# A change to a kernel

A Trainium2 kernel in Tile. Each change is traced through the code before it is run; then its result is given, and at the end why.

## The inputs

From the reference program:

~~~python
D_MODEL = 2048
BATCH = 1
SEQ = 256
DEPTH = 1
N_META = 16
HEAD_DIM = 64
RWKV_HEADS = 16
RWKV_WIDTH = RWKV_HEADS * HEAD_DIM
FOX_HEADS = 16
FOX_WIDTH = FOX_HEADS * HEAD_DIM
DECAY_LORA = 96
AAA_LORA = 96
GATE_LORA = 256
D_FF = -(-8 * D_MODEL // (3 * 256)) * 256
Q_BLOCK = 128
RMS_EPS = 1e-6
GN_EPS = 64e-5
ATTN_SCALE = HEAD_DIM ** -0.5
RWKV_SPLITS = (RWKV_WIDTH, 2 * RWKV_WIDTH, 3 * RWKV_WIDTH,
               3 * RWKV_WIDTH + DECAY_LORA, 3 * RWKV_WIDTH + DECAY_LORA + AAA_LORA)
RWKV_COLS = 3 * RWKV_WIDTH + DECAY_LORA + AAA_LORA + GATE_LORA
FOX_SPLITS = (FOX_WIDTH, 2 * FOX_WIDTH, 3 * FOX_WIDTH)
FOX_COLS = 3 * FOX_WIDTH + FOX_HEADS
N_IN = RWKV_COLS + FOX_COLS + 2 * D_MODEL
kernel_name = 'hybrid_rwkv7_fox_meta_gated_block'
F32 = jnp.float32
_drawn_inputs = setup_inputs
def setup_inputs(seed: int = 0) -> dict:
    key = jax.random.key(seed)
    ks = jax.random.split(key, 24)
    nrm = lambda k, shape, scale: jax.random.normal(k, shape, F32) * scale
    Dp = DEPTH
    return {
        'x': nrm(ks[0], (BATCH, SEQ, D_MODEL), 1.0),
        'meta_tokens': nrm(ks[1], (N_META, D_MODEL), 1.0),
        'norm1_g': 1.0 + nrm(ks[2], (Dp, D_MODEL), 0.05),
        'w_in': nrm(ks[3], (Dp, D_MODEL, N_IN), D_MODEL ** -0.5),
        'rwkv_mu': jax.random.uniform(ks[4], (Dp, RWKV_COLS), F32, 0.0, 1.0),
        'rwkv_w0': jax.random.uniform(ks[5], (Dp, RWKV_WIDTH), F32, -5.0, -1.0),
        'rwkv_w2': nrm(ks[6], (Dp, DECAY_LORA, RWKV_WIDTH), 0.5 * DECAY_LORA ** -0.5),
        'rwkv_a0': nrm(ks[7], (Dp, RWKV_WIDTH), 0.1),
        'rwkv_a2': nrm(ks[8], (Dp, AAA_LORA, RWKV_WIDTH), 0.5 * AAA_LORA ** -0.5),
        'rwkv_g2': nrm(ks[9], (Dp, GATE_LORA, RWKV_WIDTH), GATE_LORA ** -0.5),
        'rwkv_k_k': 0.85 + nrm(ks[10], (Dp, RWKV_WIDTH), 0.05),
        'rwkv_k_a': 1.0 + nrm(ks[11], (Dp, RWKV_WIDTH), 0.05),
        'rwkv_r_k': nrm(ks[12], (Dp, RWKV_HEADS, HEAD_DIM), 0.1),
        'rwkv_gn_w': 1.0 + nrm(ks[13], (Dp, RWKV_WIDTH), 0.05),
        'rwkv_gn_b': nrm(ks[14], (Dp, RWKV_WIDTH), 0.01),
        'fox_q_norm_g': 1.0 + nrm(ks[15], (Dp, HEAD_DIM), 0.05),
        'fox_k_norm_g': 1.0 + nrm(ks[16], (Dp, HEAD_DIM), 0.05),
        'fox_f_bias': jax.random.uniform(ks[17], (Dp, FOX_HEADS), F32, 1.0, 4.0),
        'w_branch_a': nrm(ks[18], (Dp, RWKV_WIDTH, D_MODEL), RWKV_WIDTH ** -0.5),
        'w_branch_b': nrm(ks[19], (Dp, FOX_WIDTH, D_MODEL), FOX_WIDTH ** -0.5),
        'w_o': nrm(ks[20], (Dp, D_MODEL, D_MODEL), D_MODEL ** -0.5),
        'norm2_g': 1.0 + nrm(ks[21], (Dp, D_MODEL), 0.05),
        'w_gate_up': nrm(ks[22], (Dp, D_MODEL, 2 * D_FF), D_MODEL ** -0.5),
        'w_down': nrm(ks[23], (Dp, D_FF, D_MODEL), D_FF ** -0.5),
    }
def setup_inputs(seed=0):
    import zlib
    import numpy as np
    out = dict(_drawn_inputs(seed))
    spreads = {}
    factors = {'rwkv_w2': 6.449,
     'rwkv_a0': 4.238,
     'rwkv_k_k': 21.54,
     'rwkv_k_a': 3.464,
     'rwkv_gn_w': 3.502,
     'rwkv_gn_b': 28.693,
     'fox_q_norm_g': 7.979,
     'fox_k_norm_g': 5.95}
    for name, (base, spread) in spreads.items():
        noise = np.random.default_rng([zlib.crc32(name.encode()), seed]).standard_normal(out[name].shape)
        drawn = base * np.exp(spread * noise) if base else spread * noise
        out[name] = __import__('jax').numpy.asarray(drawn.astype(out[name].dtype))
    for name, factor in factors.items():
        out[name] = (out[name] * factor).astype(out[name].dtype)
    return out
~~~

## The kernel

This version passes the check below. Parts that the changes do not touch are left out, as marked.

~~~python
import math
from contextlib import ExitStack
import concourse.bass as bass
import concourse.tile as tile
from concourse import mybir
from concourse._compat import with_exitstack
from concourse.masks import make_identity
F32 = mybir.dt.float32
F32R = mybir.dt.float32r
I32 = mybir.dt.int32
AF = mybir.ActivationFunctionType
ALU = mybir.AluOpType
# ... lines 13 to 15 left out
P = 128
D = 2048
NMETA = 16
T = 256
L = NMETA + T
HD = 64
MR = HD + NMETA
W = 1024
DFF = 5632
RMS_EPS = 1e-6
GN_EPS = 64e-5
KAPPA = math.exp(-0.5)
NEG = -1.0e30
R1, R2 = 0.703952253, 2.38924456
ROOT = 0.375 * R1
KT = D // P
C_FOX = 3520
C_FL = 6592
C_GATE = 6608
COLS = {}
NCOL = 0
for _n, _k in (("n1", 16), ("mu", 24), ("mu_w", 1), ("mu_a", 1), ("mu_g", 2), ("w0", 8), ("a0", 8), ("k_k", 8),
               ("k_a", 8), ("r_k", 8), ("gn_w", 8), ("gn_b", 8), ("q_g", 1), ("k_g", 1), ("n2", 16)):
    COLS[_n] = NCOL
    NCOL += _k
NLO = 464
RAWB = 4
WB = 4
ZB = 6
MB = 4
EB = 8
GATEB = 3
PSM = 4
WCOLS = 4 * L
PLACE = (0, 16, 24)
APART = (1, 32, 32)
PLACE_T = (8, 16)
# ... lines 53 to 64 stand in the diff
LANE = 24000
GAP = 250
HOLD = 3500
LERP = 2800
BIAS = 30000
STEP = 1000
NORM = 6500
SUMS = 3500
X_V = 1900
X_SC = 1600
X_EXP = 1100
X_DIV = 2600
X_PT = 2000
X_PT0 = 4400
Y_SQ = 1400
N_SUM = 2000
N_FIRST = 1800
N_ROOT = 3600
Y_KK = 2900
Y_DECAY = 1400
Y_AB = 6000
Y_MAT = 2900
Y_NEXT = 5200
Y_BONUS = 1200
Y_TRBK = 1400
Y_TRV = 1100
Y_TR0 = 1600
Y_RHS = 1400
Y_U = 1400
Y_XT = 1400
Y_QT = 1200
Y_GN = 1400
FORGET = 14000
SCALES = 2500
@with_exitstack
def hybrid_block(ctx, tc, A, out, dbg=None):
# ... lines 101 to 107 left out
    cp = ctx.enter_context(tc.tile_pool(name="cp", bufs=1))
    wp = ctx.enter_context(tc.tile_pool(name="wp", bufs=1))
    psm = ctx.enter_context(tc.tile_pool(name="psm", bufs=PSM, space=PSUM))
    psa = ctx.enter_context(tc.tile_pool(name="psa", bufs=8 - PSM, space=PSUM))
    dp = ctx.enter_context(tc.tile_pool(name="dp", bufs=1, space=DRAM))
# ... lines 113 to 126 left out
    for h in range(2):
        rows = slice(h * HD, (h + 1) * HD)
        nc.gpsimd.memset(bsum[rows, h:h + 1], 1.0)
        nc.gpsimd.memset(mup[rows, :], 1.0)
        for i, op in enumerate((ALU.is_gt, ALU.is_ge)):
            v = mup[rows, i * HD:(i + 1) * HD]
            nc.gpsimd.affine_select(out=v, in_=v, compare_op=op, fill=0.0, base=0,
                                    pattern=[[1, HD]], channel_multiplier=-1)
    for h in range(2):
        nc.gpsimd.tensor_copy(bones[:, h * HD:(h + 1) * HD], bsum[:, h:h + 1].to_broadcast([P, HD]))
# ... lines 137 to 149 left out
    nc.gpsimd.tensor_copy(allones, ones.to_broadcast([P, P]))
    xp_pool = tc.tile_pool(name="xp", bufs=1, reuse_waits="tile")
    xp = xp_pool.__enter__()
    xhl = xp.tile([P, KT, 2, L], F32R, tag="xhl", name="xhl")
# ... lines 154 to 156 left out
    lo_pool = tc.tile_pool(name="lo", bufs=1, reuse_waits="tile")
    lo = lo_pool.__enter__()
    y_pool = tc.tile_pool(name="yp", bufs=1, side="right", reuse_waits="tile")
    yp = y_pool.__enter__()
    ya = yp.tile([P, 8, T], F32, tag="ya", name="ya")
    yb = yp.tile([P, 8, T], F32, tag="yb", name="yb")
    fx_pool = tc.tile_pool(name="fx", bufs=1, side="right", reuse_waits="tile")
    fx = fx_pool.__enter__()
    rw_pool = tc.tile_pool(name="rw", bufs=1, side="right", reuse_waits="tile")
    rw = rw_pool.__enter__()
# ... lines 167 to 191 left out
    raw0 = wp.tile([P, 1024], F32, tag="raw", name="raw", bufs=RAWB)
# ... lines 193 to 203 left out
    def xsplit(i, m):
# ... lines 205 to 207 left out
        nc.vector.scalar_tensor_tensor(xl[:, k, :], src, sc, xh[:, k, :].bitcast(F32),
                                       op0=ALU.mult, op1=ALU.subtract)
    def squares(i):
        if i == 0:
            for m, src in enumerate((x0[:, :L], xs[0][:, 1, :])):
# ... lines 213 to 215 left out
        nc.vector.tensor_tensor(xsum, xsum, xs[i], op=ALU.add)
    def rsqrt_steps(pool, y, x, shape, tag):
        t = shape if pool is None else pool.tile(shape, F32, tag=tag, name=tag)
        nc.vector.tensor_scalar(y.bitcast(I32), x.bitcast(I32), -0.5, 1595932665.0, op0=ALU.mult, op1=ALU.add)
        nc.vector.tensor_tensor(t, y, y, op=ALU.mult)
        nc.vector.scalar_tensor_tensor(t, x, -1.0, t, op0=ALU.mult, op1=ALU.mult)
        nc.vector.scalar_tensor_tensor(y, t, R2, y, op0=ALU.add, op1=ALU.mult)
# ... lines 223 to 225 left out
        nc.vector.scalar_tensor_tensor(t, t, 10.0 / 3.0, t, op0=ALU.add, op1=ALU.mult)
        nc.vector.tensor_scalar(t, t, ROOT, 5.0 * ROOT, op0=ALU.mult, op1=ALU.add)
        nc.vector.tensor_tensor(y, t, y, op=ALU.mult)
        yield STEP
    def rsqrt_small(*args):
        for _ in rsqrt_steps(*args):
            pass
    def rstd1():
        parts = [et(f"{n}1").bitcast(F32R) for n in ("xqh", "xql")]
        split(*parts, xsum)
        def back():
# ... lines 237 to 240 left out
            nc.vector.tensor_scalar(ms, ps, 1.0 / D, RMS_EPS, op0=ALU.mult, op1=ALU.add)
# ... lines 242 to 246 left out
    order.__enter__()
# ... lines 248 to 252 left out
    def wload(parts, n, between=None, lay=None):
        raw = wp.tile([P, 1024], F32, tag="raw", name="raw", bufs=RAWB)
        wh = wp.tile([P, WCOLS], F32R, tag="wh", name="wh", bufs=WB)
        wl = wp.tile([P, WCOLS], F32R, tag="wl", name="wl", bufs=WB)
        if lay is not None:
            (_, _, shape, ((_, src),)), = parts
            odd, *first = lay
            nc.sync.dma_start(raw.rearrange("p (k c) -> p k c", c=shape[1]), src)
            if odd is None:
                rr = raw.rearrange("p (r c) -> p r c", c=T)
                th, tl = (t.rearrange("p (r c) -> p r c", c=L)[:, :, s:s + T] for t, s in zip((wh, wl), first))
            else:
                rr = raw.rearrange("p (j q c) -> p q j c", q=2, c=shape[1])
                th, tl = ((t if odd else t[:, s:s + 1024]).rearrange("p (q e) -> p q e", q=2)
                          [:, :, odd and s:(odd and s) + 512].rearrange("p q (j c) -> p q j c", c=shape[1])
                          for t, s in zip((wh, wl), first))
            nc.scalar.activation(th, rr, AF.Copy)
            nc.vector.tensor_tensor(tl, rr, th.bitcast(F32), op=ALU.subtract)
            return [(th, tl)]
        res = []
        for prow, c0, shape, srcs in parts:
# ... lines 274 to 277 left out
            kw = {f"d{i}": d for i, d in enumerate(shape)}
            def v(t):
                return t[:prow, c0:c0 + size].rearrange(f"p ({names}) -> p {names}", **kw)
            for sel, src in srcs:
                nc.sync.dma_start(v(raw)[sel], src)
            if between is not None:
                between(len(res))
            cs_ = slice(c0, c0 + size)
            nc.scalar.activation(wh[:prow, cs_], raw[:prow, cs_], AF.Copy)
            nc.vector.tensor_tensor(wl[:prow, cs_], raw[:prow, cs_], wh[:prow, cs_].bitcast(F32), op=ALU.subtract)
# ... lines 288 to 292 left out
    def mm3(ps, wh, wl, ah, al, first, last):
        nc.tensor.matmul(ps, wh, ah, start=first, stop=False)
        nc.tensor.matmul(ps, wh, al, start=False, stop=False)
        nc.tensor.matmul(ps, wl, ah, start=False, stop=last)
# ... lines 297 to 301 left out
    def stage(st):
        try:
            step = next(st[1]) or HOP
# ... lines 305 to 307 left out
        step, st[2] = step if isinstance(step, tuple) else (step, None)
        st[0] = clock[0] + step
# ... lines 310 to 315 left out
    def slot(ns):
# ... lines 317 to 320 left out
        group = []
        for st in due:
            if st[2] and st[2][0] == "fox":
# ... lines 324 to 326 left out
                group = [c for c in mate if c[0] <= clock[0]] + [st]
            else:
                group = [st]
                if st[2]:
                    group += [c for c in due if c[2] and c[2][0] == "fox" and st[2][1] + c[2][1] <= 8 - PSM][:1]
            break
        if group:
            clock[2] = 0.0
            for st in group:
                stage(st)
            clock[1] = clock[0] + max(GAP, MIX * clock[2])
    def finish_job():
        if pending:
            pending.pop()()
    def run(jobs):
        for load, mul in jobs:
            w = load()
            finish_job()
            pending.append(lambda w=w, mul=mul: mul(w))
    def drain():
        finish_job()
        while streams:
            stage(min(streams, key=lambda st: st[0]))
    def mm2(ps, wh, wl, act, first, last):
        if last:
            nc.tensor.matmul(ps[:, :T], wl, act[:, 0, :], start=False, stop=False)
        nc.tensor.matmul(ps.rearrange("p (a t) -> p a t", a=2), wh, act, start=first, stop=last)
        if not last:
            nc.tensor.matmul(ps[:, :T], wl, act[:, 0, :], start=False, stop=False)
    def halves(dst, ps):
        nc.scalar.activation(dst, ps[:, :T], AF.Copy)
        nc.vector.tensor_tensor(dst, dst, ps[:, T:], op=ALU.add)
    def cm_jobs(wap, nk, act, n0, n, post, alloc=main_ps, name="cm", two=True, lay=PLACE):
        box = []
        cols = wap.shape[1]
        nm, kb = cols // P, 1024 // cols
        def mk(q):
            def load():
                return wload([(P, 0, [kb, cols], [((ALL,), kblock(wap[q * kb * P:(q + 1) * kb * P, :]))])], 1024,
                             lay=lay)
            def mul(w):
                (wh, wl), = w
                if q == 0:
                    box.extend(alloc(f"{name}_{m}") for m in range(nm))
                for m in range(nm):
                    ms = slice(m * P, (m + 1) * P)
                    for k in range(kb):
                        kt = q * kb + k
                        a = act[:, kt, :, n0:n0 + n]
                        if n == T and two:
                            mm2(box[m], wh[:, k % 2, k // 2, ms], wl[:, k % 2, k // 2, ms], a, kt == 0, kt == nk - 1)
                        else:
                            mm3(box[m][:, :n], wh[:, k % 2, k // 2, ms], wl[:, k % 2, k // 2, ms], a[:, 0], a[:, 1],
                                kt == 0, kt == nk - 1)
                        slot(3 * n / 2.4)
                if q == nk // kb - 1:
                    post(box)
            return load, mul
        return [mk(q) for q in range(nk // kb)]
    def lerp(ps, rows, mucol, dst, full, later=None):
        z = zt_("z")
        d = zt_("zd")
        if full:
            nc.gpsimd.memset(z[:rows, 0:1], 0.0)
            nc.vector.tensor_tensor(z[:rows, 1:1 + L], ps[:rows, :L], rsb[:rows], op=ALU.mult)
            pr, cu, n = z[:rows, 0:L], z[:rows, 1:1 + L], L
        else:
            nc.vector.tensor_tensor(z[:rows, 0:T + 2], ps[:rows, :T + 2], rsb[:rows, NMETA - 2:], op=ALU.mult)
            pr, cu, n = z[:rows, 1:T + 1], z[:rows, 2:T + 2], T
        if later is None:
            nc.vector.tensor_tensor(d[:rows, :n], pr, cu, op=ALU.subtract)
        else:
            nc.gpsimd.tensor_tensor(d[:rows, :n], pr, cu, op=ALU.subtract)
        def finish():
            nc.vector.scalar_tensor_tensor(dst, d[:rows, :n], mucol, cu, op0=ALU.mult, op1=ALU.add)
            if later is not None:
# ... lines 403 to 405 left out
        if later is None:
# ... lines 407 to 409 left out
    def split(hi, lo_, src):
        nc.scalar.activation(hi, src, AF.Copy)
        nc.vector.tensor_tensor(lo_, src, hi.bitcast(F32), op=ALU.subtract)
# ... lines 413 to 424 left out
    def lora_jobs():
        box = []
        def mk(q):
            def load():
                raw = raw0 if q == 0 else wp.tile([P, 1024], F32, tag="raw", name="raw", bufs=RAWB)
                wh = wp.tile([P, WCOLS], F32R, tag="wh", name="wh", bufs=WB)
                wl = wp.tile([P, WCOLS], F32R, tag="wl", name="wl", bufs=WB)
                if q > 0:
                    nc.sync.dma_start(raw[:, :2 * NLO], A["lora"][q])
                if 0 < q < 7:
                    xload(q + 1)
                for k in range(2):
                    cs = slice(k * NLO, (k + 1) * NLO)
                    if q == 0 and k == 0:
                        nc.vector.tensor_copy(wh[:, cs], raw[:, cs])
                    xsplit(q, k)
                    if q > 0 or k > 0:
                        nc.scalar.activation(wh[:, cs], raw[:, cs], AF.Copy)
                    nc.vector.tensor_tensor(wl[:, cs], raw[:, cs], wh[:, cs].bitcast(F32), op=ALU.subtract)
# ... lines 444 to 447 left out
            def mul(w):
                if q == 0:
                    box.extend((main_ps if i < 2 else aux_ps)(f"lo{i}") for i in range(4))
                pw, pa, pg0, pg1 = box[:4]
                wh, wl = w
                outs = ((pw, 0, 96, 0, L), (pa, 96, 112, 0, L), (pg0, 208, P, 14, T + 2), (pg1, 208 + P, P, 14, T + 2))
                for k in range(2):
                    kt = q * 2 + k
                    if q == 0:
                        for i, (w_, x_) in enumerate(((wh, xh), (wh, xl), (wl, xh))):
                            for ps, c0, m, n0, n in outs:
                                nc.tensor.matmul(ps[:m, :n], w_[:, k, c0:c0 + m], x_[:, kt, n0:n0 + n],
                                                 start=kt == 0 and i == 0, stop=False)
                        continue
                    for ps, c0, m, n0, n in outs:
                        mm3(ps[:m, :n], wh[:, k, c0:c0 + m], wl[:, k, c0:c0 + m],
                            xh[:, kt, n0:n0 + n], xl[:, kt, n0:n0 + n], False, kt == KT - 1)
                if q == 6:
                    box.append(rstd1())
                if q == 7:
                    for i, rows in enumerate((96, 112)):
                        z = zt_(f"p{i}")
                        nc.scalar.activation(z[:rows, :L], box[i][:rows, :L], AF.Copy)
                        box[i] = z
                    spawn(token_scales(*box), SCALES)
            return load, mul
# ... lines 474 to 480 left out
    def lora_post(pw, pa, pg0, pg1):
# ... lines 482 to 484 left out
        split(twh, twl, tw[:96, :L])
        ad = zt_("ad")
        lerp(pa, 96, vc("mu_a")[:96], ad[:96, :L], True)
        split(adh, adl, ad[:96, :L])
        nc.vector.tensor_tensor(fl[flr, :], pa[flr, :L], rsb[flr], op=ALU.mult)
        nc.vector.tensor_scalar(fl[flr, :], fl[flr, :], vc("mu_a")[flr], None, op0=ALU.add)
        for i, pg in enumerate((pg0, pg1)):
# ... lines 492 to 494 left out
            split(sgh[:, i, :], sgl[:, i, :], sg[:, :T])
    def forget_gate():
# ... lines 497 to 501 left out
        nc.vector.scalar_tensor_tensor(fa[flr, :L], fl[flr, :], 0.0, fa[flr, :L], op0=ALU.min, op1=ALU.subtract)
        nc.vector.tensor_tensor_scan(fc[flr, :], ones[flr, 0:1].to_broadcast([16, L]),
                                     fa[flr, :L], 0.0, op0=ALU.mult, op1=ALU.add)
# ... lines 505 to 526 left out
        ps = aux_ps(name)
# ... lines 528 to 532 left out
    def head_norms(xs, root, dst, floor, name):
        parts = []
        for m in range(2):
            hi, lo_ = (zt_(f"{n}{name}{m}")[:, :L].bitcast(F32R) for n in ("nh", "nl"))
            split(hi, lo_, xs[m])
# ... lines 538 to 540 left out
        for m in range(2):
            ps = aux_ps(f"{name}{m}")[:, :L]
            for i, part in enumerate(parts[m]):
# ... lines 544 to 557 left out
        for m in range(2):
            nc.vector.tensor_tensor(xs[m], xs[m], zs[m], op=ALU.mult)
            nc.vector.scalar_tensor_tensor(ys[m], xs[m], -3.0, ys[m], op0=ALU.add, op1=ALU.mult)
            nc.vector.scalar_tensor_tensor(dst[:, m, :], ys[m], -0.5, dst[:, m, :], op0=ALU.mult, op1=ALU.mult)
    def rwkv_jobs(g):
        c0 = g * 256
        box = {"done": []}
        for nm in ("k", "v", "r"):
            box[nm] = et(f"{nm}{g}")
        jobs = []
        def post(nm, off, full):
            def f(pss):
                for m in range(2):
                    mc = vc("mu", off // P + g * 2 + m)
                    dst = box[nm]
                    lerp(pss[m], P, mc, dst[:, m, :] if full else dst[:, m, :T], full, box["done"])
            return f
        for nm, off, full in (("k", 1024, True), ("v", 2048, True), ("r", 0, False)):
            n0, n = (0, L) if full else (14, T + 2)
            jobs += cm_jobs(w_in[:, off + c0:off + c0 + 256], KT, xhl, n0, n, post(nm, off, full), name=f"{nm}{g}", lay=APART)
        def load():
# ... lines 579 to 581 left out
        def mul(w):
            (uh, ul), (gh, gl) = w
            gg = box["gg"] = ot(f"gg{g}")
# ... lines 585 to 591 left out
            with tc.manual_schedule(engines={nc.scalar.engine}):
                for m in range(2):
                    nc.scalar.activation(gg[:, m, :], pgs[m], AF.Copy)
                for nm, i, dh, dl, bname in (("sig", 0, twh, twl, "w0"), ("aa", 1, adh, adl, "a0")):
                    dst = box[nm] = et(f"{nm}{g}")
# ... lines 597 to 602 left out
            spawn(rwkv_bg(g, box), HOP)
        jobs.append((load, mul))
# ... lines 605 to 609 left out
    def bcast(ap, n):
        return ap.unsqueeze(1).to_broadcast([P, n, ap.shape[1]])
    def rwkv_bg(g, box):
        kr, vr, rr, sg_, ag, gg = (box[n] for n in ("k", "v", "r", "sig", "aa", "gg"))
        rr = rr[:, :, :T]
        vi = lambda n, m: vc(n, 2 * g + m)
        while len(box["done"]) < 6:
# ... lines 617 to 619 left out
        for m in range(2):
            nc.vector.tensor_scalar(kf[:, m, :], ag[:, m, :], 1.0, vi("k_a", m), op0=ALU.subtract, op1=ALU.mult)
        nc.vector.scalar_tensor_tensor(kf, kf, 1.0, kr, op0=ALU.add, op1=ALU.mult)
# ... lines 623 to 630 left out
        yield from head_norms([sq[:, m, :] for m in range(2)], root, kk,
                              lambda x_, ps: nc.vector.tensor_scalar(x_, ps, 1e-24, None, op0=ALU.max), f"ss{g}")
        yield Y_KK
        cs = et(f"cs{g}")
        for m in range(2):
            nc.vector.tensor_tensor_scan(cs[:, m, :], scanm, sg_[:, m, :], 0.0, op0=ALU.mult, op1=ALU.add)
        dd = et(f"dd{g}")
        ex = sg_
        nc.vector.tensor_tensor(ex, cs, sg_, op=ALU.subtract)
        nc.scalar.activation(ex, ex, AF.Exp, scale=-KAPPA)
        nc.scalar.activation(dd, cs, AF.Exp, scale=-KAPPA)
        nc.scalar.activation(cs, cs, AF.Exp, scale=KAPPA)
        di = cs
# ... lines 644 to 664 left out
        split(*parts, sq[:, :, :T])
        yield Y_AB
        NK = nkt(f"NK{g}")
# ... lines 668 to 685 left out
        for h in range(2):
            nc.vector.tensor_tensor(NK0[:MR, h, :, 0:NMETA],
                                    pss[h][:MR, :2 * NMETA].rearrange("p (m w) -> p m w", w=NMETA),
                                    mup[:MR, :NMETA].unsqueeze(1).to_broadcast([MR, 2, NMETA]), op=ALU.mult)
# ... lines 690 to 710 left out
        for m in range(2):
            ps = aux_ps(f"bs{g}{m}")[:, :T]
            for i, part in enumerate(parts):
# ... lines 714 to 716 left out
            nc.gpsimd.tensor_scalar(bo[:, m, :], bo[:, m, :], vi("gn_b", m), None, op0=ALU.add)
        yield Y_BONUS
        BK, SV = (bst(t, f"{t}{g}") for t in ("bt", "sv"))
# ... lines 720 to 729 left out
        ps = aux_ps(f"trv{g}")
# ... lines 731 to 738 left out
        ps = aux_ps(f"tr0{g}")
# ... lines 740 to 753 left out
        for s_ in range(31):
            n, w = s_ // 3 + 1, 31 - s_
            tv, xv = lt[:, 0:n, s_ + 1:], lx[:, 0:n, s_ + 1:]
            nc.vector.tensor_tensor(tv, lx[:, 0:n, s_:s_ + 1].to_broadcast([LANES, n, w]),
                                ln[:, s_:s_ + 1, s_ + 1:].to_broadcast([LANES, n, w]), op=ALU.mult)
            nc.vector.tensor_tensor(xv, xv, tv, op=ALU.add)
# ... lines 760 to 771 left out
        def step(c, S, BK, SV, NK, X, Y):
            last, first = c == 3, c < 0
            nt = NMETA if first else HD
            ii = lambda m: m if first else m * 4 + c
            mine = slice(0, 2) if first else slice(c, c + 5, 4)
# ... lines 777 to 783 left out
            yield Y_RHS, ("chain", 1 if first else 2)
# ... lines 785 to 788 left out
            if not first:
# ... lines 790 to 801 left out
            if not first:
# ... lines 803 to 805 left out
            if not last:
                S2 = st_(f"S{g}{c}")
                dcb = dc[:, :, c + 1:c + 2].to_broadcast([P, 2, HD])
                src = pv2(ps)
                if not first:
                    Sa = st_(f"Sa{g}{c}")
                    nc.vector.tensor_tensor(Sa, src, S0, op=ALU.add)
# ... lines 813 to 817 left out
            if not first:
                nc.scalar.activation(Y.rearrange("p (m c) v -> p m c v", m=2)[:, :, c, :], pv2(psy), AF.Copy)
            yield HOP if last else (HOP, ("chain", 1))
        S = [None]
        SVm = SV
        meta_steps = step(-1, S, BK0, SV0, NK0, X0, None)
# ... lines 824 to 828 left out
        ps = aux_ps(f"QT{g}")
        up, dn = (lambda h: slice(h * HD, h * HD + 32)), (lambda h: slice(h * HD + 32, h * HD + HD))
        for i in range(8):
            for h in range(2):
                pe_mm(ps[dn(h), 32 * i:32 * i + 32], N12[up(h), i, :], XT[up(h), i, :], start=True, stop=True)
        for h in range(2):
            nc.scalar.activation(QT[dn(h)].rearrange("p i s -> p (i s)"), ps[dn(h), 0:256], AF.Copy)
        next(meta_steps)
        yield Y_QT, ("chain", 2)
        ps = aux_ps(f"X12{g}")
        for i in range(8):
            for h in range(2):
                pe_mm(ps[up(h), 32 * i:32 * i + 32], QT[dn(h), i, :], X[dn(h), i, 32:64], start=True, stop=True)
# ... lines 842 to 844 left out
        Y = mt(f"Y{g}")
        for c in range(4):
            yield from step(c, S, BK, SV, NK, X, Y)
        s1 = rw.tile([P, 8], F32, tag="g8", name=f"s1{g}", bufs=4)
        s2 = rw.tile([P, 8], F32, tag="g8", name=f"s2{g}", bufs=4)
        nc.vector.tensor_reduce(s1, Y, axis=AX.X, op=ALU.add)
        nc.vector.tensor_scalar(s1, s1, 1.0 / HD, None, op0=ALU.mult)
        nc.vector.tensor_tensor(Y, Y, s1.unsqueeze(2).to_broadcast([P, 8, HD]), op=ALU.subtract)
# ... lines 853 to 855 left out
        nc.vector.tensor_reduce(s2, ysq, axis=AX.X, op=ALU.add)
        nc.vector.tensor_scalar(s1, s2, 1.0 / HD, GN_EPS, op0=ALU.mult, op1=ALU.add)
        yield from rsqrt_steps(rw, s2, s1, [P, 8], "gt")
        nc.vector.tensor_tensor(Y, Y, s2.unsqueeze(2).to_broadcast([P, 8, HD]), op=ALU.mult)
        yield NORM
        ps = aux_ps(f"yT{g}")
# ... lines 862 to 872 left out
        for m in range(2):
            nc.vector.scalar_tensor_tensor(yg[:, m, :], yg[:, m, :], vi("gn_w", m), bo[:, m, :],
                                           op0=ALU.mult, op1=ALU.add)
# ... lines 876 to 884 left out
    def fox_jobs(g):
# ... lines 886 to 895 left out
        def q_norms(sqs):
            for i, (d, ps) in enumerate(head_sums(hs, sqs, f"fss{g}")):
                nc.vector.tensor_scalar(d, ps, 1.0 / HD, eps1[:, i:i + 1], op0=ALU.mult, op1=ALU.add)
            yield from rsqrt_steps(fx, hr, hs, [P, 8], "ht")
            nc.vector.tensor_tensor(hs, hs, hr, op=ALU.mult)
            ready.append(1)
        def k_norms(sqs):
# ... lines 903 to 905 left out
            yield from head_norms(sqs, root, kn,
                                  lambda x_, ps: nc.vector.scalar_tensor_tensor(
                                      x_, ps, 1.0 / HD, epsw, op0=ALU.mult, op1=ALU.add), f"fk{g}")
            ready.append(1)
        def post(dst, n):
            def f(pss):
                sqs = []
                for m in range(2):
                    ps = pss[m]
                    if dst is vv:
# ... lines 916 to 918 left out
                    if dst is qn:
# ... lines 920 to 925 left out
                if dst is vv:
                    spawn(fox_bg(g, qn, kn, vv, hs, hr, ready), HOP)
                else:
                    spawn((q_norms if dst is qn else k_norms)(sqs), SUMS)
            return f
        for off, dst, n0, n in ((0, qn, NMETA, T), (1024, kn, 0, L), (2048, vv, 0, L)):
            jobs += cm_jobs(w_in[:, off + c0:off + c0 + 256], KT, xhl, n0, n, post(dst, n), name=f"f{off}{g}",
                            lay=PLACE if dst is qn else APART)
        return jobs
    def fox_bg(g, qn, kn, vv, hs, hr, ready):
# ... lines 936 to 947 left out
        while len(ready) < 2 or not gate_done:
# ... lines 949 to 952 left out
        cmb = cmask.unsqueeze(1).to_broadcast([P, 2, P])
        def biases(m):
# ... lines 955 to 957 left out
            nc.sync.dma_start(bias, ncd[h0:h0 + 2, :].unsqueeze(0).to_broadcast([P, 2, L]))
            for h in range(2):
                for t, b_ in enumerate((b1[:, h, :], bias[:, h, :])):
                    nc.gpsimd.tensor_scalar(b_, bias[:, h, :NMETA + (t + 1) * P], cq[:, t, h0 + h:h0 + h + 1],
                                            hs[:, qc(t, m, h)], op0=ALU.add, op1=ALU.mult)
            nc.gpsimd.tensor_tensor(b1[:, :, d0], b1[:, :, d0], cmb, op=ALU.add)
            nc.gpsimd.tensor_tensor(bias[:, :, d1], bias[:, :, d1], cmb, op=ALU.add)
            return b1, bias
        nq = [NMETA + P, L]
        def scores(m, b1, bias):
# ... lines 968 to 974 left out
            for t in range(2):
                n = nq[t]
                for h in range(2):
# ... lines 978 to 980 left out
                    nc.vector.tensor_tensor_reduce(s[:, :n], pss[h][:, cq_[t]], bb, 1.0, -3.0e38, op0=ALU.add,
# ... lines 982 to 1025 left out
    with tc.manual_schedule(engines={nc.scalar.engine, nc.vector.engine}):
        warm = cp.tile([P, 1], F32, tag="warm", name="warm")
        nc.scalar.activation(warm, bsum[:, 0:1], AF.Exp)
        run(lora_jobs())
# ... lines 1030 to 1038 left out
    def gate_jobs():
        j, b = todo.pop(0)
        def post(pss):
            for m in range(2):
                if gt is None:
# ... lines 1044 to 1046 left out
                    spilled.add((j, b))
# ... lines 1048 to 1050 left out
        return cm_jobs(w_in[:, col:col + 256], KT, xhl, NMETA, T, post, name=f"zg{b}{j}")
    for g in range(4):
        run(rwkv_jobs(g))
        run(fox_jobs(g))
        for _ in range(BETWEEN if g < 3 else 0):
            run(gate_jobs())
    while len(todo) > 1:
        run(gate_jobs())
# ... lines 1059 to 1061 left out
    rw_pool.__exit__(None, None, None)
    fx_pool.__exit__(None, None, None)
    gt_pool = tc.tile_pool(name="gt", bufs=1, reuse_waits="tile")
    gt = gt_pool.__enter__()
    ys_pool = tc.tile_pool(name="ys", bufs=1, side="right", reuse_waits="tile")
    ys = ys_pool.__enter__()
    yas = ys.tile([P, 8, 2, L], F32R, tag="yas", name="yas")
    ybs = ys.tile([P, 8, 2, L], F32R, tag="ybs", name="ybs")
    mg_pool = tc.tile_pool(name="mg", bufs=1, side="right", reuse_waits="tile")
    mgp = mg_pool.__enter__()
    mgh = mgp.tile([P, KT, T], F32R, tag="mgh", name="mgh")
    mgl = mgp.tile([P, KT, T], F32R, tag="mgl", name="mgl")
    def split_group(g):
        for dst, src in ((yas, ya), (ybs, yb)):
            gs = slice(2 * g, 2 * g + 2)
            split(dst[:, gs, 0, NMETA:], dst[:, gs, 1, NMETA:], src[:, gs])
    def branch_jobs(j):
        tl = gate_tile(j)
        for b in range(2):
            if (j, b) in spilled:
                nc.sync.dma_start(tl[:, b], zgd[j, :, b])
        jobs = []
        def post(b):
            def f(pss):
                if b == 0:
                    tf = tl.rearrange("p b m t -> p (b m) t")
                    nc.vector.tensor_tensor(tf, tf, bcast(rsb[:, NMETA:], 4), op=ALU.mult)
                    nc.scalar.activation(tl, tl, AF.Sigmoid)
                for m in range(2):
                    nc.vector.tensor_tensor(tl[:, b, m, :], pss[m][:, :T], tl[:, b, m, :], op=ALU.mult)
                if b == 1:
                    nc.vector.tensor_tensor(tl[:, 0], tl[:, 0], tl[:, 1], op=ALU.add)
                    split(mgh[:, 2 * j:2 * j + 2, :], mgl[:, 2 * j:2 * j + 2, :], tl[:, 0])
            return f
        for b, (wn, act) in enumerate((("w_branch_a", yas), ("w_branch_b", ybs))):
            jobs += cm_jobs(A[wn][0][:, j * 256:(j + 1) * 256], 8, act, NMETA, T, post(b),
                            alloc=aux_ps, name=f"br{b}{j}", two=False, lay=APART)
        return jobs
    ahead = gate_jobs()
    for g, job in enumerate(ahead):
        run([job])
        split_group(g)
    for j in range(8):
        run(branch_jobs(j))
    finish_job()
    order.__exit__(None, None, None)
    gt_pool.__exit__(None, None, None)
    lo_pool.__exit__(None, None, None)
    xp_pool.__exit__(None, None, None)
# ... lines 1111 to 1117 stand in the diff
    def tm_jobs(wap, nk, ah, al, post, name, lay=PLACE_T):
        box = []
        def mk(q):
            def load():
                return wload([(P, 0, [2, 512], [((ALL,), kblock(wap[q * 256:(q + 1) * 256, :]))])], 1024,
                             lay=(None, *lay))
            def mul(w):
                (wh, wl), = w
                if q == 0:
                    box.extend(main_ps(f"{name}_{t}") for t in range(2))
                end = q == nk // 2 - 1
                for k, t in ((0, 0), (1, 0), (0, 1), (1, 1)):
                    kt = q * 2 + k
                    ts_ = slice(t * P, (t + 1) * P)
                    first, last = kt == 0, kt == nk - 1
                    o = box[t].rearrange("p (a c) -> p a c", a=2)
                    hi, lo_ = wh[:, 2 * k:2 * k + 2], wl[:, 2 * k:2 * k + 2]
                    nc.tensor.matmul(o, ah[:, kt, ts_], hi, start=first, stop=False)
                    nc.tensor.matmul(o, al[:, kt, ts_], hi, start=False, stop=False)
                    nc.tensor.matmul(o, ah[:, kt, ts_], lo_, start=False, stop=last)
                    if end and k == 1:
                        post(t, box[t])
            return load, mul
        return [mk(q) for q in range(nk // 2)]
    for j in range(4):
        js = slice(j * 512, (j + 1) * 512)
        nc.sync.dma_start(hh[:, :, js], x[:, js].rearrange("(t p) c -> p t c", p=P))
        def post(t, ps, j=j, js=js):
            nc.vector.tensor_tensor(hh[:, t, js], ps, hh[:, t, js], op=ALU.add)
            jk = hp.tile([P, 512], F32, tag="jk", name=f"jk{j}{t}", bufs=2)
            nc.scalar.activation(jk, hh[:, t, js], AF.Square, accum_out=ss2[:, t, j:j + 1])
            if t == 0:
                return
            for k in range(4 * j, 4 * j + 4):
# ... lines 1152 to 1154 left out
                tmp = hp.tile([P, T], F32, tag="htmp", name=f"htmp{k}", bufs=3)
                nc.vector.tensor_scalar(tmp, pt, vc("n2", k), None, op0=ALU.mult)
                split(hts[:, k, 0, NMETA:], hts[:, k, 1, NMETA:], tmp)
        run(tm_jobs(A["w_o"][0][:, js], KT, mgh, mgl, post, f"wo{j}"))
    finish_job()
    nc.vector.tensor_reduce(rs2, ss2, axis=AX.X, op=ALU.add)
    ms2 = hp.tile([P, 2], F32, tag="ms2", name="ms2")
    nc.vector.tensor_scalar(ms2, rs2, 1.0 / D, RMS_EPS, op0=ALU.mult, op1=ALU.add)
    rsqrt_small(hp, rs2, ms2, [P, 2], "rst2")
    obs = [hp.tile([P, P], F32, tag="ob", name=f"ob{t}", bufs=2) for t in range(2)]
    for t in range(2):
        nc.vector.tensor_copy(obs[t], rs2[:, t:t + 1].to_broadcast([P, P]))
    def spread():
        prb = aux_ps("prb")[:, :T]
        for t in range(2):
            pe_tr(prb[:, t * P:(t + 1) * P], obs[t], ident)
        nc.vector.tensor_copy(rsb2, prb)
        return
        yield
    spawn(spread(), SPREAD)
    dump("hh", hh)
    mg_pool.__exit__(None, None, None)
    ys_pool.__exit__(None, None, None)
    y_pool.__exit__(None, None, None)
    ap_pool = tc.tile_pool(name="ap", bufs=1, side="right", reuse_waits="tile")
    acp = ap_pool.__enter__()
    NF = DFF // P
    ach = acp.tile([P, NF, T], F32R, tag="ach", name="ach")
    acl = acp.tile([P, NF, T], F32R, tag="acl", name="acl")
    wgu = A["w_gate_up"][0]
    for j in range(DFF // 512):
        gs = [hp.tile([P, T], F32, tag="ga", name=f"ga{j}{m}", bufs=8) for m in range(4)]
        def post_gate(pss, gs=gs):
            for g, ps in zip(gs, pss):
                halves(g, ps)
                nc.vector.tensor_tensor(g, g, rsb2, op=ALU.mult)
                nc.scalar.activation(g, g, AF.Silu)
        def post_up(pss, gs=gs, j=j):
            for m, (g, ps) in enumerate(zip(gs, pss)):
                ub = hp.tile([P, T], F32, tag="ub", name=f"ub{j}{m}", bufs=2)
                halves(ub, ps)
                nc.vector.tensor_tensor(ub, ub, rsb2, op=ALU.mult)
                nc.vector.tensor_tensor(ub, ub, g, op=ALU.mult)
                split(ach[:, 4 * j + m, :], acl[:, 4 * j + m, :], ub)
        run(cm_jobs(wgu[:, j * 512:(j + 1) * 512], KT, hts, NMETA, T, post_gate, name=f"gt{j}"))
        run(cm_jobs(wgu[:, DFF + j * 512:DFF + (j + 1) * 512], KT, hts, NMETA, T, post_up, alloc=aux_ps, name=f"up{j}"))
    wdn = A["w_down"][0]
# ... lines 1202 to 1209 stand in the diff
            fs, ps_ = slice(at, at + n), slice(fast[at], fast[at] + n)
            at += n
            h = lambda k, t: acp_h[:, ps_, k, t, :].bitcast(F32)
            l = lambda k, t: acp_l[:, ps_, k, t, :].bitcast(F32)
            f = [sst[:, fs, i, 1, :] for i in range(3)] + [acp_l[:, ps_, 0, 1, :]]
            hi = [sst[:, fs, i, 0, :] for i in range(3)] + [acp_h[:, ps_, 0, 1, :]]
            f32 = [hp.tile([P, T], F32, tag="ga", name=f"s{at}{i}", bufs=8)[:, :n * P].rearrange("p (i c) -> p i c", c=P)
# ... lines 1217 to 1231 stand in the diff
                nc.scalar.activation(hi[i], f32[i], AF.Copy)
                nc.vector.tensor_tensor(f[i], f32[i], hi[i].bitcast(F32), op=ALU.subtract)
            yield PAIRS
    def a_of(i, k, t):
        return acp_h[:, i, k, t, :], acp_l[:, i, k, t, :]
    def s_of(i, n):
        return a_of(i, 0, 1) if n == 3 else tuple(sst[:, fast.index(i), n, a, :] for a in range(2))
    def rows(ap):
        return ap.rearrange("p (r c) -> p r c", c=T)
    def product(ps, a, w, half, first, last):
        o = ps.rearrange("p (a c) -> p a c", a=2)
        hi, lo_ = (x_[:, 2 * half:2 * half + 2] for x_ in w)
        nc.tensor.matmul(o, a[0], hi, start=first, stop=False)
        nc.tensor.matmul(o, a[1], hi, start=False, stop=False)
        nc.tensor.matmul(o, a[0], lo_, start=False, stop=last)
        slot(3 * 512 / 2.4)
    def split_tiles():
        return [wp.tile([P, WCOLS], F32R, tag=t, name=t, bufs=WB).rearrange("p (r c) -> p r c", c=L)[:, :, s:s + T]
                for t, s in zip(("wh", "wl"), PLACE_T)]
    def slow_jobs(i, cg, cs, end):
        def mk(x_):
            def load():
                j = 2 * cg + x_
                return wload([(P, 0, [2, 512], [((ALL,), kblock(wdn[i * 256:(i + 1) * 256, j * 512:(j + 1) * 512]))])],
                             1024, lay=(None, *PLACE_T))
            def mul(w):
                if not cs:
                    cs.extend(main_ps(f"dn{cg}{n}") for n in range(4))
                first = i == slow[0]
                for t in range(2):
                    for k in range(2):
                        product(cs[2 * t + x_], a_of(i, k, t), w[0], k, first and k == 0, end and k == 1)
                    if end:
# ... lines 1265 to 1325 stand in the diff
        for c in range(512 // n):
            cs_ = slice(j * 512 + c * n, j * 512 + (c + 1) * n)
            nc.vector.tensor_tensor(hh[:, t, cs_], ps[:, c * n:(c + 1) * n], hh[:, t, cs_], op=ALU.add)
            (nc.scalar if c else nc.sync).dma_start(out[0][t * P:(t + 1) * P, cs_], hh[:, t, cs_])
# ... lines 1330 to 1341 stand in the diff
def _laid_out(inputs):
    import numpy as np
    a = {n: np.asarray(v) for n, v in inputs.items()}
    h = np.concatenate([a["meta_tokens"], a["x"][0]], axis=0)
    hT = h.T.reshape(KT, P, L).transpose(1, 0, 2)
    w = a["w_in"][0]
    lora = np.concatenate([w[:, 3072:3264], w[:, C_FL:C_FL + 16], w[:, 3264:3520]], axis=1)
    lora = lora.reshape(KT // 2, 2, P, NLO).transpose(0, 2, 1, 3).reshape(KT // 2, P, 2 * NLO)
    cols = np.zeros((P, NCOL), np.float32)
    def put(name, v):
        c = COLS[name]
        if v.shape[0] > P:
            cols[:, c:c + v.shape[0] // P] = v.reshape(-1, P).T
        else:
            cols[:v.shape[0], c] = v
    mu = a["rwkv_mu"][0]
    put("n1", a["norm1_g"][0])
    put("mu", mu[0:3072])
    put("mu_w", mu[3072:3168])
    put("mu_a", np.concatenate([mu[3168:3264], a["fox_f_bias"][0]]))
    put("mu_g", mu[3264:3520])
    for name in ("w0", "a0", "k_k", "k_a", "gn_w", "gn_b"):
        put(name, a["rwkv_" + name][0])
    put("r_k", a["rwkv_r_k"][0].reshape(-1))
    for name in ("q", "k"):
        put(name + "_g", np.concatenate([a[f"fox_{name}_norm_g"][0]] * 2))
    put("n2", a["norm2_g"][0])
    hT0 = np.concatenate([hT[:, 0], a["norm1_g"][0][:P, None]], axis=1)
    return {"hT0": hT0, "hT": hT, "lora": lora, "cols": cols}
def kernel(**inputs):
    import numpy as _np
    import concourse.bacc as _bacc
    import concourse.tile as _tile
    from concourse import mybir as _mybir
# ... lines 1376 to 1379 left out
    for name in _INS + list(laid):
# ... lines 1381 to 1388 left out
~~~

## The check

Each version is built for the chip and then run in the instruction-level simulator with its race detector on. The run must end, and the outputs must be finite and agree with the reference within bounds. A version can fail by a data race, a semaphore race, a deadlock, NaN or inf, wrong values, a read of memory that it has not written, or a refusal by the build. The simulator fills memory that was never written with NaN and refuses most reads of bytes that still belong to an earlier tile. Tile gives a tile its slot at its first write; tiles of one tag take their slots in the order in which the code first writes them, while other ready work may be reordered; a deadlock over slots is found when the kernel is built.

## Change 1, to the kernel above

~~~diff
--- before.py
+++ after.py
@@ -53,12 +53,15 @@
 LANES = 108
 BETWEEN = 2
 MIX = 0.47
-FAST = [0, 1, 2, 3, 4, 5, 6]
+FAST = list(range(7))
 BATCHES = (2, 2, 2, 1)
 SLOW = list(range(7, 22))
-ORDER = [SLOW[:8] + [i for pair in zip(FAST, SLOW[8:]) for i in pair],
-         [i for n, f in enumerate(FAST) for i in (SLOW[2 * n], f, SLOW[2 * n + 1])] + SLOW[14:]]
+LEAD = (12, 1)
+EVERY = ((1, 2), (1, 1))
+TOGETHER = (3, 2)
 PAIRS = 5500
+FETCH = 4
+KEPT = 5
 HOP = 3050
 SPREAD = 12000
 PREP = 5200
@@ -1111,7 +1114,8 @@
     hp_pool = tc.tile_pool(name="hp", bufs=1, reuse_waits="tile")
     hp = hp_pool.__enter__()
     hh = hp.tile([P, 2, D], F32, tag="hh", name="hh")
-    hts = hp.tile([P, KT, 2, L], F32R, tag="hts", name="hts")
+    ht_pool = tc.tile_pool(name="ht", bufs=1, reuse_waits="tile")
+    hts = ht_pool.__enter__().tile([P, KT, 2, L], F32R, tag="hts", name="hts")
     ss2 = hp.tile([P, 2, 4], F32, tag="ss2", name="ss2")
     rs2 = hp.tile([P, 2], F32, tag="rs2", name="rs2")
     rsb2 = hp.tile([P, T], F32, tag="rsb2", name="rsb2")
@@ -1202,8 +1206,11 @@
     fast = FAST
     slow = [i for i in range(NF // 2) if i not in fast]
     acp_h, acp_l = (t.rearrange("p (i k) (t c) -> p i k t c", k=2, t=2) for t in (ach, acl))
-    sst = hp.tile([P, KT, 2, L], F32R, tag="hts", name="sst").rearrange("p k a t -> p (k a t)")
-    sst = sst[:, :len(fast) * 6 * P].rearrange("p (i s a c) -> p i s a c", i=len(fast), s=3, a=2)
+    finish_job()
+    ht_pool.__exit__(None, None, None)
+    dn_pool = tc.tile_pool(name="dnp", bufs=1, reuse_waits="tile")
+    dn = dn_pool.__enter__()
+    sst = dn.tile([P, len(fast), 3, 2, P], F32R, tag="sst", name="sst")
     def sums_of_pairs():
         at = 0
         for n in BATCHES:
@@ -1217,15 +1224,15 @@
                    for i in range(4)]
             def tt(i, x_, y_, op):
                 nc.vector.tensor_tensor(f32[i], x_, y_, op=op)
-            tt(0, h(0, 1), h(1, 1), ALU.add)
+            tt(0, h(0, 1), h(1, 1), ALU.subtract)
             tt(0, f32[0], l(0, 1), ALU.add)
-            tt(0, f32[0], l(1, 1), ALU.add)
+            tt(0, f32[0], l(1, 1), ALU.subtract)
             tt(1, f32[0], h(0, 0), ALU.subtract)
             tt(1, f32[1], l(0, 0), ALU.subtract)
             tt(2, h(0, 0), h(0, 1), ALU.subtract)
             tt(2, f32[2], l(0, 0), ALU.add)
             tt(2, f32[2], l(0, 1), ALU.subtract)
-            tt(3, h(1, 0), f32[1], ALU.subtract)
+            tt(3, f32[1], h(1, 0), ALU.add)
             tt(3, f32[3], l(1, 0), ALU.add)
             yield PAIRS
             for i in range(4):
@@ -1265,61 +1272,65 @@
                         post(cg, t, x_, cs[2 * t + x_])
             return load, mul
         return [mk(0), mk(1)]
-    def fast_jobs(i, cg, cs, ps, end):
+    def fast_steps(i, cg, cs, ps, end):
+        first = i == fast[0]
         box = {}
         def b(k, x_):
             return wdn[i * 256 + k * P:i * 256 + (k + 1) * P, cg * 1024 + x_ * 512:cg * 1024 + (x_ + 1) * 512]
+        def tile_of():
+            return dn.tile([P, 1024], F32, tag="tt", name="tt", bufs=KEPT)
+        def halved(n):
+            t = box["t"]
+            w = split_tiles()
+            split(*(x_[:, :2 * n] for x_ in w), rows(t)[:, :2 * n])
+            return w
         def load0():
-            ra, rb = (wp.tile([P, 1024], F32, tag="raw", name="raw", bufs=RAWB) for _ in range(2))
-            nc.sync.dma_start(ra, wdn[i * 256:i * 256 + P, cg * 1024:(cg + 1) * 1024])
-            for x_ in range(2):
-                nc.sync.dma_start(rb[:, (1 - x_) * 512:(2 - x_) * 512], b(1, x_))
-            box["r"] = rows(ra), rows(rb)
-            w = split_tiles()
-            split(*(t[:, 0:2] for t in w), box["r"][0][:, 0:2])
+            t = box["t"] = tile_of()
+            nc.sync.dma_start(t[:, :512], b(0, 0))
+            nc.sync.dma_start(t[:, 512:], b(1, 1))
+        def split0():
+            t = box["t"]
+            w = halved(2)
+            nc.gpsimd.dma_start(t.rearrange("p (x c) -> p x c", x=2),
+                                b(0, 1).unsqueeze(1).to_broadcast([P, 2, 512]), accum_op=ALU.add)
             return w
-        def load1():
-            w = split_tiles()
-            split(*w, box["r"][1])
+        def split1():
+            t = box["t"]
+            w = halved(2)
+            nc.gpsimd.dma_start(t[:, :512], b(1, 1), accum_op=ALU.add)
+            nc.sync.dma_start(t[:, 512:], b(1, 0))
             return w
-        def load2():
-            (b11, b12), (b22, b21) = ([r[:, 0:2], r[:, 2:4]] for r in box["r"])
-            w, v = split_tiles(), split_tiles()
-            ts = [rows(hp.tile([P, 1024], F32, tag="tt", name="tt", bufs=2)) for _ in range(2)]
-            t1, t2, t3, t4 = (t[:, 2 * n:2 * n + 2] for t in ts for n in range(2))
-            for o, x_, y_ in ((t1, b12, b11), (t2, b22, t1), (t3, b22, b12), (t4, b21, t2)):
-                nc.vector.tensor_tensor(o, x_, y_, op=ALU.subtract)
-            split(*w, ts[0])
-            box["v"] = v, ts[1]
+        def split2():
+            t = box["t"]
+            w = halved(2)
+            nc.gpsimd.dma_start(t[:, :512], b(1, 0), accum_op=ALU.add)
             return w
-        def load3():
-            v, t = box["v"]
-            split(*v, t)
-            return v
-        first = i == fast[0]
+        def split3():
+            return halved(1)
         def mul0(w):
             if not ps:
                 ps.extend(aux_ps(f"dnp{cg}{n}") for n in range(4))
             product(ps[0], a_of(i, 0, 0), w, 0, first, end)
+            product(cs[1], s_of(i, 3), w, 1, False, False)
         def mul1(w):
-            product(cs[1], s_of(i, 3), w, 0, False, False)
+            product(ps[1], s_of(i, 0), w, 0, first, end)
+            product(ps[3], s_of(i, 2), w, 1, first, end)
+        def mul2(w):
+            product(ps[2], s_of(i, 1), w, 0, first, end)
             product(cs[0], a_of(i, 1, 0), w, 1, False, False)
-        def mul2(w):
-            product(ps[1], s_of(i, 0), w, 0, first, end)
-            product(ps[2], s_of(i, 1), w, 1, first, end)
         def mul3(w):
-            product(ps[3], s_of(i, 2), w, 0, first, end)
-            product(cs[2], a_of(i, 1, 1), w, 1, False, False)
+            product(cs[2], a_of(i, 1, 1), w, 0, False, False)
             if end:
                 sums_of_products(cg, ps)
-        return [(load0, mul0), (load1, mul1), (load2, mul2), (load3, mul3)]
+        return load0, [(split0, mul0), (split1, mul1), (split2, mul2), (split3, mul3)]
     def sums_of_products(cg, ps):
         p1, p5, p6, p7 = ps
         h11, h12, h21, h22 = (hh[:, t, (2 * cg + x_) * 512:(2 * cg + x_ + 1) * 512] for t in range(2) for x_ in range(2))
         u = hp.tile([P, 512], F32, tag="jk", name=f"u{cg}", bufs=2)
         nc.scalar.activation(u, p1, AF.Copy)
-        for o, x_ in ((u, p6), (h11, p1), (h12, p5), (h12, u), (u, p7), (h22, p5), (h21, u), (h22, u)):
-            nc.vector.tensor_tensor(o, x_, o, op=ALU.add)
+        for o, x_, op in ((u, p6, ALU.add), (h11, p1, ALU.add), (h12, p5, ALU.add), (h12, u, ALU.subtract),
+                          (u, p7, ALU.add), (h22, p5, ALU.add), (h21, u, ALU.add), (h22, u, ALU.subtract)):
+            nc.vector.tensor_tensor(o, o, x_, op=op)
     def post(cg, t, x_, ps):
         j = 2 * cg + x_
         n = 256 if j == 3 else 512
@@ -1330,12 +1341,31 @@
     spawn(sums_of_pairs(), 2 * PAIRS)
     for cg in range(2):
         cs, ps = [], []
-        for i in ORDER[cg]:
-            if i in fast:
-                run(fast_jobs(i, cg, cs, ps, i == fast[-1]))
-            else:
-                run(slow_jobs(i, cg, cs, i == ORDER[cg][-1]))
+        plain = [job for i in SLOW for job in slow_jobs(i, cg, cs, i == SLOW[-1])]
+        quick, at = [], 0
+        while at < len(FAST):
+            group = [fast_steps(i, cg, cs, ps, i == FAST[-1]) for i in FAST[at:at + TOGETHER[cg]]]
+            quick += [(load if n == 0 else None, steps[n]) for n in range(4) for load, steps in group]
+            at += TOGETHER[cg]
+        loads = [load for load, _ in quick]
+        lead, (slow_n, quick_n) = LEAD[cg], EVERY[cg]
+        def ahead(n):
+            for k in range(n):
+                if loads[k] is not None:
+                    loads[k]()
+                    loads[k] = None
+        run(plain[:lead])
+        del plain[:lead]
+        n = 0
+        while n < len(quick):
+            ahead(min(n + FETCH, len(quick)))
+            run([step for _, step in quick[n:n + quick_n]])
+            n += quick_n
+            run(plain[:slow_n])
+            del plain[:slow_n]
+        run(plain)
     finish_job()
+    dn_pool.__exit__(None, None, None)
     hp_pool.__exit__(None, None, None)
     ap_pool.__exit__(None, None, None)
 _INS = ['x', 'w_in', 'rwkv_w2', 'rwkv_a2', 'rwkv_g2', 'w_branch_a', 'w_branch_b', 'w_o', 'w_gate_up', 'w_down']
~~~

### Trace

1. The diff, in order.
 - Constants: `LEAD = (12, 1)`, `EVERY = ((1, 2), (1, 1))`, `TOGETHER = (3, 2)`, `FETCH = 4` and `KEPT = 5` replace `ORDER`.
 - `hts` moves from pool `hp` to its own pool `ht`.
 - `sst` moves to a new pool `dnp`, shaped [128, 7, 3, 2, 128].
 - `sums_of_pairs`: signs change in sums 0 and 3.
 - `fast_jobs` becomes `fast_steps`: one `tt` tile per pair (`bufs=KEPT`), accumulating DMAs from GpSimd, and a new spread of products over `ps` and `cs`.
 - `sums_of_products`: some adds become subtracts.
 - The driver loop interleaves `plain` and `quick`.
 - `dn_pool.__exit__` is added.

2. Space. The old `hts` tag took 16*2*272*4 = 34816 bytes and the old `tt` took 2*4096 = 8192, together 43008. The new pool takes 7*3*2*128*4 = 21504 for `sst` and 5*4096 = 20480 for `tt`, together 41984. The total does not grow.

3. Does anything still read `hts` when its pool closes? The last `up` job's `mul` waits in `pending`, and `finish_job()` stands before `ht_pool.__exit__`. All readers are recorded by then. `spread()` does not touch `hts`; its `obs` and `rsb2` stay in `hp`. The exit order `dn`, `hp` nests correctly.

4. Activation sums, with A11=h(0,0), A12=h(1,0), A21=h(0,1), A22=h(1,1). S0 = A21-A22, S1 = S0-A11, S2 = A11-A21, S3 = S1+A12. The low parts follow: `l(0,1)` added, `l(1,1)` subtracted, `l(1,0)` added. S3 overwrites `acp_h[:, ps_, 0, 1, :]` only after the first `yield PAIRS`, when S0 and S2 have already read it.

5. Weight tile contents.
 - `load0`: [B11 | B22].
 - After `split0`, B12 is added to both halves: [B11+B12 | B22+B12].
 - After `split1`: [B11+B12+B22 | B21].
 - After `split2`: left half is the sum of all four blocks.
 Each `halved` reads before the DMA that changes the tile is traced, so Tile has both the WAR and the RAW edges. The repeated dimension is in the source only, and no destination element is named twice. The accumulates come from `nc.gpsimd`, as the Trainium skill's page "DMA: Bandwidth & Descriptors" requires. The half that `split1` loads from sync is disjoint from the half it accumulates.

6. Products. p1=A11·B11, p5=S0(B11+B12), p7=S2(B22+B12), p6=S1(B11+B12+B22); cs[1]+=S3·B22, cs[0]+=A12·B21, cs[2]+=A22·(all four).
 - C11 = p1+cs0, correct.
 - C12 = p5-(p1+p6)+S3·B22. As S0-S1=A11, this is A11·B12 + (S3-S1)B22 = A11·B12+A12·B22, correct.
 - C22 = p5-(p1+p6+p7) = A21·B12+A22·B22, correct.
 - C21 = p1+p6+p7+cs2 = A21·B11+A22·B21, correct.
 The subtracts are `tensor_tensor(o, o, x_)`, o minus x, with at most one PSUM input. The algebra closes.

7. Slots of `tt`. For cg=0 `quick` holds groups of 3, 3 and 1 pairs, 28 entries, with loads at 0,1,2,12,13,14,24. At n=10 `ahead(14)` loads 12 and 13 into tiles 3 and 4. At n=12 load 14 needs the slot of tile 0, whose last use, `split3` at entry 9, was traced at n=8. No cycle. For cg=1 the loads sit at 0,1,8,9,16,17,24, and at most four tiles are held. `ahead` covers entry n before its split in each trip, since FETCH is 4.

8. Are the sums ready for cg=0? A slow `mul` has four products of 640 ns. The lead of 12 gives a clock of 30720 before the first fast product. Batches are due to write near 16500, 27500, 38500 and 49500. Pair 0 is used near 30720 and pair 2, in batch two, near 35800. Pair 4 belongs to the second group, many slots later. The omitted lines of `slot` could delay a stage, but the margins are several thousand ns.

9. Who opens each `cs` bank for cg=0? `first = i == slow[0]` gives start on k=0 for `cs[2 * t + x_]`. Job (7, x=0) opens cs[0] and cs[2], and job (7, x=1) opens cs[1] and cs[3]. Both are among the 12 lead jobs, and the fast products with `first=False` add afterwards. Closed for cg=0. For the ends, 18 plain jobs follow the lead, 14 trips use 14, and the last 4 carry the slow[-1] jobs after all quick steps.

10. The same for cg=1, where `LEAD[1]` is 1.
 - `run(plain[:1])`: only job (7, x=0). It allocates all four `cs` tiles and opens cs[0] and cs[2].
 - Trip n=0, `quick_n`=1: entry 0 is pair 0's (split0, mul0). `mul0` issues `product(cs[1], s_of(0, 3), w, 1, False, False)`: three matmuls into cs[1] with start=False, though no start has been issued there.
 - Then `run(plain[:1])`: job (7, x=1). At t=0, k=0, `product(cs[1], a_of(7, 0, 0), ..., first=True)` issues `start=True` on cs[1].
 Does `run` perhaps reorder these? It holds one job and finishes it before the next is pending, so the `mul` order is (7,0), quick 0, (7,1). Both write the same tile, and matmuls complete in program order.

11. Effect. By the Trainium skill's PSUM page, a matmul with `first_mm` clears the bits and overwrites its outputs. Cs[1]'s 512 columns are fully rewritten, so pair 0's S3·B22 is lost. The early matmuls may have added onto the bank's previous contents, but that is erased too. Pair 1's `mul0` comes at n=1, after the start, and survives. No later line restores the lost product.
 Size: C12 for cg=1 is rows 0..127, columns 1536..2047. S3 combines four blocks over 128 contraction rows, against 5632 rows in all: about sqrt(512/5632) = 0.3 of the down projection's spread. It is far above rounding, and finite.

12. Other uses in cg=1. cs[0] and cs[2] are opened before `mul2` and `mul3`. Each `ps` bank opens with i == fast[0] in its own first product. After 28 trips one of the 29 plain jobs remains, job (21, x=1), so the closing reads are last.

13. Weighing. The algebra, slots, space and DMA ordering hold. The certain fault on every schedule is the late start on cs[1] in the second column group, which discards one product. The first start=False matmul on a recycled bank could conceivably be objected to as a read of stale bytes, but it is a write under the written bits. The forecast is finite wrong values in the upper-right output block.

Verdict before the run: it gives wrong values (chance of passing: 4 in 100).

### Result

The version read memory that it had not written, or went out of bounds.

~~~text
RuntimeError: Attempt to read data for psum tensor dn11_15356 (id: 467) accessed memory that's potentially conflicting with
  - dn01_14389 (line 117, id: 459)
~~~

## Trying a fix

Step 10 found this order. `dn11_15356` (id 467) is `cs[1]` of the second column group; `mul0`'s first matmul there, with `start=False`, reads a bank still marked for `dn01_14389` (id 459, line 117). The refusal precedes step 11's loss; job (7, x=1) must come first.

~~~diff
--- before.py
+++ after.py
@@ -1272,5 +1272,5 @@
                         post(cg, t, x_, cs[2 * t + x_])
             return load, mul
-        return [mk(0), mk(1)]
+        return [mk(1), mk(0)]
     def fast_steps(i, cg, cs, ps, end):
         first = i == fast[0]
~~~

With lead 1, job (7, x=1) opens `cs[1]` and `cs[3]` before entry 0, and (7, x=0) opens `cs[0]` and `cs[2]` before `mul2` at entry 4. Raising the lead to 2 alone would close `cs[2]` before entry 27. Here 1 + 28 jobs leave (21, x=1) after that entry and (21, x=0) last. Slots and space keep their counts. The remaining risk is a race or wrong value that the refusal hid. Chance of passing: 84 in 100.

The patched version passed the check.

The run confirms that job (7, x=1) before entry 0 ends the refusal and that no other fault shows; the patched version was not run on a chip. The patch cures the order, but swaps all slow pairs in both groups. The quote "must come first" is too strong: coming before `mul0` suffices. The halved store at `j == 3` no longer belongs to the last job; `post` could use `j == 2`.

## Why change 1 failed

The rule comes from the message: an accumulating matmul counts as a read of its output tile, so where an earlier tile's matmuls left the written bits set, the first matmul into a tile on a recycled bank is refused as a read of the earlier tile's bytes, unless it starts the group or the tile's own bytes were written before it.

A chip would be harmed too (not run): by the Trainium skill's PSUM page the later start overwrites the bank, so pair 0's product is lost. In the old kernel `ORDER[1]` began with `SLOW[0]`, and both its jobs ran before any fast one.

The trace in hindsight. Steps 9 to 11 found the right bank and order, but step 13 set the outcome wrongly: "it is a write under the written bits". A matmul with `start=False` adds where the bit is set, so it depends on the old contents. Step 11 had itself said that these matmuls "may have added onto the bank's previous contents", then dismissed that because a later start erases it. The check refuses most reads of bytes that still belong to an earlier tile, and does so when they happen, before any output is compared.

The eight `dn` and `dnp` tiles of the first group, with `PSM = 4` and `bufs=8 - PSM`, show that the second group gets recycled banks. That `main_ps` and `aux_ps` draw on these two pools stands in left-out lines; the message itself shows that `dn11` took the bank of `dn01`. The first access to each new tile was therefore the event to rank first. The lost product in step 11 is a real second effect of the same order, which the patched version removes as well. The recounts of trips and loads in steps 7, 9 and 12 hold.

To carry over. When a change reorders jobs that share PSUM accumulators, find the first matmul into each bank in every column group. If it has `start=False` on a recycled bank whose bits are set, and nothing wrote the new tile before, expect the refusal of the stale read before any wrong value.
